# Order of the matmuls and semaphore waits in the first half of the first input-projection piece on the tensor engine

A Trainium2 kernel in raw Bass, reviewed for correctness before it was run.

## The reference

~~~python
import math
import jax, jax.numpy as jnp
from jax import lax
import numpy as np
D_MODEL = 1024
BATCH = 1
SEQ = 256
DEPTH = 1
HEAD_DIM = 64
A_Q_HEADS = D_MODEL // HEAD_DIM
A_KV_HEADS = A_Q_HEADS // 4
A_HALF_WINDOW = 128
B_GROUPS = ((128, 1), (512, 4), (2048, 16))
B_HEADS_PER_GROUP = 4
B_N_HEADS = B_HEADS_PER_GROUP * len(B_GROUPS)
TOTAL_BIAS_HEADS = A_Q_HEADS + B_N_HEADS
N_BUCKETS = 32
MAX_DISTANCE = 1024
N_EXPERTS = 32
TOP_K = 4
D_FF = D_MODEL
SWIGLU_LIMIT = 7.0
SWIGLU_ALPHA = 1.702
EPS = 1e-5
NEG_INF = -1e30
A_Q_W = A_Q_HEADS * HEAD_DIM
A_KV_W = A_KV_HEADS * HEAD_DIM
B_QKV_W = B_N_HEADS * HEAD_DIM
B_OUT_W = B_HEADS_PER_GROUP * HEAD_DIM
IN_WIDTHS = (A_Q_W, A_KV_W, A_KV_W, B_QKV_W, B_QKV_W, B_QKV_W, D_MODEL, D_MODEL)
IN_WIDTH = sum(IN_WIDTHS)
kernel_name = "hybrid_gated_window_dilated_attn_moe"
def rmsnorm(x, g):
    xf = x.astype(jnp.float32)
    y = xf * lax.rsqrt(jnp.mean(xf * xf, axis=-1, keepdims=True) + EPS)
    return (y * g.astype(jnp.float32)).astype(x.dtype)
def t5_buckets(rel):
    half = N_BUCKETS // 2
    max_exact = half // 2
    ret = np.where(rel > 0, half, 0)
    n = np.abs(rel)
    large = max_exact + (np.log(np.maximum(n, 1) / max_exact)
                         / np.log(MAX_DISTANCE / max_exact) * (half - max_exact)).astype(np.int32)
    large = np.minimum(large, half - 1)
    return (ret + np.where(n < max_exact, n, large)).astype(np.int32)
def banded_attention(q, k, v, half_window, dilation, bias_table, sink, valid_len):
    n, L, hkv, g, dh = q.shape
    W = half_window
    nb = L // W
    qb = q.reshape(n, nb, W, hkv, g, dh)
    def band(t):
        tp = jnp.pad(t, ((0, 0), (W, W), (0, 0), (0, 0))).reshape(n, nb + 2, W, hkv, dh)
        return jnp.concatenate([tp[:, :-2], tp[:, 1:-1], tp[:, 2:]], axis=2)
    kb, vb = band(k), band(v)
    off = np.arange(3 * W)[None, :] - W - np.arange(W)[:, None]
    kpos = np.arange(nb)[:, None] * W + np.arange(3 * W)[None, :] - W
    mask = (np.abs(off) <= W)[None] & ((kpos >= 0) & (kpos < valid_len))[:, None, :]
    bias = bias_table[t5_buckets(off * dilation)].astype(jnp.float32)
    bias = jnp.transpose(bias, (2, 0, 1)).reshape(hkv, g, 1, W, 3 * W)
    s = jnp.einsum('nbqhgd,nbkhd->nhgbqk', qb, kb).astype(jnp.float32) * (dh ** -0.5) + bias
    s = jnp.where(mask, s, NEG_INF)
    m = jnp.max(s, axis=-1, keepdims=True)
    if sink is not None:
        sk = sink.astype(jnp.float32).reshape(hkv, g, 1, 1, 1)
        m = jnp.maximum(m, sk)
    p = jnp.exp(s - m)
    denom = jnp.sum(p, axis=-1, keepdims=True)
    if sink is not None:
        denom = denom + jnp.exp(sk - m)
    out = jnp.einsum('nhgbqk,nbkhd->nbqhgd', p / denom, vb.astype(jnp.float32)).astype(q.dtype)
    lse = (m + jnp.log(denom))[..., 0]
    return out.reshape(n, L, hkv, g, dh), lse.reshape(n, hkv, g, L)
def windowed_gqa(q, k, v, sinks, rel_bias):
    b, s = q.shape[:2]
    qg = q.reshape(b, s, A_KV_HEADS, A_Q_HEADS // A_KV_HEADS, HEAD_DIM)
    out, _ = banded_attention(qg, k, v, A_HALF_WINDOW, 1, rel_bias[:, :A_Q_HEADS], sinks, s)
    return out.reshape(b, s, A_Q_W)
def dilated_attention(q, k, v, rel_bias):
    b, s = q.shape[:2]
    H = B_HEADS_PER_GROUP
    outs, lses = [], []
    for gi, (window, dil) in enumerate(B_GROUPS):
        hw = window // (2 * dil)
        L = s // dil
        Lp = -(-L // hw) * hw
        def to_sub(t):
            t = t.reshape(b, L, dil, H, HEAD_DIM).transpose(0, 2, 1, 3, 4).reshape(b * dil, L, H, HEAD_DIM)
            return jnp.pad(t, ((0, 0), (0, Lp - L), (0, 0), (0, 0)))
        c0 = A_Q_HEADS + gi * H
        o, l = banded_attention(to_sub(q[:, :, gi])[:, :, :, None], to_sub(k[:, :, gi]), to_sub(v[:, :, gi]),
                                hw, dil, rel_bias[:, c0:c0 + H], None, L)
        o = o[:, :L, :, 0].reshape(b, dil, L, H, HEAD_DIM).transpose(0, 2, 1, 3, 4).reshape(b, s, H, HEAD_DIM)
        l = l[:, :, 0, :L].reshape(b, dil, H, L).transpose(0, 3, 1, 2).reshape(b, s, H)
        outs.append(o)
        lses.append(l)
    w = jax.nn.softmax(jnp.stack(lses, axis=0), axis=0)
    y = jnp.sum(w[..., None] * jnp.stack(outs, axis=0).astype(jnp.float32), axis=0)
    return y.astype(q.dtype).reshape(b, s, B_OUT_W)
def moe(h, router_w, router_b, w_gate, b_gate, w_up, b_up, w_down, b_down):
    b, s, d = h.shape
    hf = h.reshape(b * s, d)
    logits = (hf @ router_w + router_b).astype(jnp.float32)
    top_val, top_idx = lax.top_k(logits, TOP_K)
    probs = jax.nn.softmax(top_val, axis=-1)
    combine = jnp.sum(jax.nn.one_hot(top_idx, N_EXPERTS, dtype=jnp.float32) * probs[..., None], axis=1)
    y = jnp.zeros((b * s, d), jnp.float32)
    for e in range(N_EXPERTS):
        gate = jnp.minimum(hf @ w_gate[e] + b_gate[e], SWIGLU_LIMIT)
        up = jnp.clip(hf @ w_up[e] + b_up[e], -SWIGLU_LIMIT, SWIGLU_LIMIT)
        act = gate * jax.nn.sigmoid(SWIGLU_ALPHA * gate) * (up + 1.0)
        y = y + combine[:, e:e + 1] * (act @ w_down[e] + b_down[e])
    return y.astype(h.dtype).reshape(b, s, d)
def setup_inputs(seed: int = 0) -> dict:
    key = jax.random.key(seed)
    ks = jax.random.split(key, 20)
    nrm = jax.random.normal
    f32 = jnp.float32
    Ly = DEPTH
    return {
        "x": nrm(ks[0], (BATCH, SEQ, D_MODEL), f32),
        "norm_mix": 1.0 + 0.02 * nrm(ks[1], (Ly, D_MODEL), f32),
        "w_in": nrm(ks[2], (Ly, D_MODEL, IN_WIDTH), f32) * D_MODEL ** -0.5,
        "b_in": 0.02 * nrm(ks[3], (Ly, IN_WIDTH), f32),
        "sinks": 0.5 * nrm(ks[4], (Ly, A_Q_HEADS), f32),
        "rel_bias": 0.2 * nrm(ks[5], (N_BUCKETS, TOTAL_BIAS_HEADS), f32),
        "w_branch_a": nrm(ks[6], (Ly, A_Q_W, D_MODEL), f32) * A_Q_W ** -0.5,
        "w_branch_b": nrm(ks[7], (Ly, B_OUT_W, D_MODEL), f32) * B_OUT_W ** -0.5,
        "w_out": nrm(ks[8], (Ly, D_MODEL, D_MODEL), f32) * D_MODEL ** -0.5,
        "norm_ffn": 1.0 + 0.02 * nrm(ks[9], (Ly, D_MODEL), f32),
        "router_w": nrm(ks[10], (Ly, D_MODEL, N_EXPERTS), f32) * D_MODEL ** -0.5,
        "router_b": 0.01 * nrm(ks[11], (Ly, N_EXPERTS), f32),
        "w_gate": nrm(ks[12], (Ly, N_EXPERTS, D_MODEL, D_FF), f32) * D_MODEL ** -0.5,
        "b_gate": 0.01 * nrm(ks[13], (Ly, N_EXPERTS, D_FF), f32),
        "w_up": nrm(ks[14], (Ly, N_EXPERTS, D_MODEL, D_FF), f32) * D_MODEL ** -0.5,
        "b_up": 0.01 * nrm(ks[15], (Ly, N_EXPERTS, D_FF), f32),
        "w_down": nrm(ks[16], (Ly, N_EXPERTS, D_FF, D_MODEL), f32) * D_FF ** -0.5,
        "b_down": 0.01 * nrm(ks[17], (Ly, N_EXPERTS, D_MODEL), f32),
        "norm_final": 1.0 + 0.02 * nrm(ks[18], (D_MODEL,), f32),
    }
def reference(x, norm_mix, w_in, b_in, sinks, rel_bias, w_branch_a, w_branch_b, w_out,
              norm_ffn, router_w, router_b, w_gate, b_gate, w_up, b_up, w_down, b_down, norm_final):
    b, s, _ = x.shape
    split_points = [int(c) for c in np.cumsum(IN_WIDTHS)[:-1]]
    for layer in range(DEPTH):
        h = rmsnorm(x, norm_mix[layer])
        proj = h @ w_in[layer] + b_in[layer]
        qa, ka, va, qb, kb, vb, ga, gb = jnp.split(proj, split_points, axis=-1)
        ya = windowed_gqa(qa.reshape(b, s, A_Q_HEADS, HEAD_DIM),
                          ka.reshape(b, s, A_KV_HEADS, HEAD_DIM),
                          va.reshape(b, s, A_KV_HEADS, HEAD_DIM),
                          sinks[layer], rel_bias)
        grp = (b, s, len(B_GROUPS), B_HEADS_PER_GROUP, HEAD_DIM)
        yb = dilated_attention(qb.reshape(grp), kb.reshape(grp), vb.reshape(grp), rel_bias)
        merged = (jax.nn.sigmoid(ga) * (ya @ w_branch_a[layer])
                  + jax.nn.sigmoid(gb) * (yb @ w_branch_b[layer]))
        x = x + merged @ w_out[layer]
        h2 = rmsnorm(x, norm_ffn[layer])
        x = x + moe(h2, router_w[layer], router_b[layer], w_gate[layer], b_gate[layer],
                    w_up[layer], b_up[layer], w_down[layer], b_down[layer])
    return rmsnorm(x, norm_final)
_drawn_inputs = setup_inputs
def setup_inputs(seed=0):
    import zlib
    import numpy as np
    out = dict(_drawn_inputs(seed))
    spreads = {}
    factors = {'sinks': 64.0,
     'b_gate': 25.131,
     'b_up': 36.86,
     'b_down': 24.117,
     'norm_final': 24.43,
     'norm_mix': 2.826,
     'router_b': 4.802}
    for name, (base, spread) in spreads.items():
        noise = np.random.default_rng([zlib.crc32(name.encode()), seed]).standard_normal(out[name].shape)
        drawn = base * np.exp(spread * noise) if base else spread * noise
        out[name] = __import__('jax').numpy.asarray(drawn.astype(out[name].dtype))
    for name, factor in factors.items():
        out[name] = (out[name] * factor).astype(out[name].dtype)
    return out
~~~

## The kernel before

This version passed the check below.

Parts that the change does not touch are left out, as marked.

~~~python
from contextlib import ExitStack
import numpy as np
import concourse.bass as bass
from concourse import mybir
F32 = mybir.dt.float32
F32R = mybir.dt.float32r
I32 = mybir.dt.int32
ALU = mybir.AluOpType
ACT = mybir.ActivationFunctionType
AX = mybir.AxisListType
P = 128
BANK = 512
S, D = 256, 1024
TT = S // P
KC = D // P
DH = 64
QA, KVA = 16, 4
HB, NG = 4, 3
DILATION = (1, 4, 16)
B_HALF = 64
A_HALF = 128
NU = QA + HB * NG
BUCKETS, MAX_DISTANCE = 32, 1024
E, TOPK = 32, 4
CAP = 64
PASSES = S // CAP
FAR = 1000.0
LIMIT, ALPHA, EPS, NEG = 7.0, 1.702, 1e-5, -1e30
SCALE = DH ** -0.5
T_QA, T_KA, T_VA, T_QB, T_KB, T_VB, T_GA, T_GB, T_END = np.cumsum(
    [0, QA * DH, KVA * DH, KVA * DH, HB * NG * DH, HB * NG * DH, HB * NG * DH, D, D]) // P
IN_WIDTH = int(T_END) * P
SLOT = 2 * D
PIECE = SLOT // KC
Q_A, K_A, V_A, Q_B, K_B, V_B, GATE_A, GATE_B, W_B = (int(t) * P // PIECE for t in (
    T_QA, T_KA, T_VA, T_QB, T_KB, T_VB, T_GA, T_GB, T_END))
W_A = W_B + 1
W_OUT = W_A + D // PIECE
N_PIECES = W_OUT + D // PIECE
RAW, SPLIT = 5, 3
QUADS = KC // 2
# ... lines 42 to 60 left out
def build(nc, io, out, scratch):
# ... lines 62 to 64 left out
    GROUPS = len(groups)
    N_GATE = W_B - GATE_A
    ctx = ExitStack()
    def sem(name):
        return ctx.enter_context(nc.semaphore(name))
# ... lines 70 to 76 left out
    with ctx:
        psum = ctx.enter_context(nc.psum_tensor("psum", [P, 8 * BANK], F32))
# ... lines 79 to 84 left out
        piece_lo = place("piece_lo", [P, SPLIT, SLOT], F32R)
        hT_lo = place("hT_lo", [P, KC, S], F32R)
        square = place("square_sb", [P, 4, P])
        ident, tri, ones, slots = (square[:, i, :] for i in range(4))
# ... lines 89 to 95 left out
        at_hT = here[0]
        hT_hi = place("hT_hi", [P, KC, S], F32R)
        at_qk = here[0]
        qaT = place("qaT", [P, QA // 2, S])
# ... lines 100 to 114 left out
        STATS = 5
# ... lines 116 to 183 left out
        slot_places += [at_last + i * SLOT * 4 for i in range(3)] + [at_router, at_h2T]
        assert at_last + 3 * SLOT * 4 <= at_probsT and len(slot_places) == 5 * QUADS
        slot = [nc.alloc_sbuf_tensor_at(f"slot{i}", [P, 2, D], F32, offset=at) for i, at in enumerate(slot_places)]
        square_in, rows_in, table_in, gu_rows_in, sinks_in = (sem(n) for n in (
# ... lines 188 to 190 left out
        raw_in = [sem(f"raw_in{i}") for i in range(RAW)]
        hi_done, lo_done, piece_up = sem("hi_done"), sem("lo_done"), sem("piece_up")
        sumsq_done, vec, x2_up = sem("sumsq_done"), sem("vec"), sem("x2_up")
        inverse_done, root_done = sem("inverse_done"), sem("root_done")
        h_done, columns_up, columns_done, table_up, table_done = (sem(n) for n in (
            "h_done", "columns_up", "columns_done", "table_up", "table_done"))
        gu_bias_up, gu_bias_done, hT_up, hT_hi_done, hT_lo_done = (sem(n) for n in (
            "gu_bias_up", "gu_bias_done", "hT_up", "hT_hi_done", "hT_lo_done"))
        table_out = sem("table_out")
        window_in = [sem(f"window_in{i}") for i in range(2)]
# ... lines 201 to 229 left out
        PROJ, SCORE, TURN, PV = (0, 1), (2, 3), (4, 5), (6, 7)
        MIX = {4: 2, 0: 3, 1: 0, 2: 1, 3: 2}
        GU_BIAS, COLUMNS, TABLE = 3, 6, 7
        WIDE = 4
        GU, GATHER, DOWN, Y = 0, 2, 3, 4
        LOGITS, RANKS = 0, 1
# ... lines 236 to 239 left out
        def _(sp):
            def load_piece(p):
                if p >= RAW:
                    sp.wait_ge(lo_done, p - RAW + 1)
                dst = raw[:, p % RAW, :]
                if p < W_B:
# ... lines 246 to 292 left out
            for i in range(RAW):
                sp.wait_ge(lo_done, N_PIECES - RAW + 1 + i)
                load_first(3 + i)
            sp.wait_ge(piece_up, W_OUT + 1)
# ... lines 297 to 346 left out
        def _(act):
            roots = [0]
            def root(at, n):
                roots[0] += 1
                act.wait_ge(inverse_done, roots[0])
                nc.scalar.activation(stats[:, at:at + n], stats[:, at:at + n], ACT.Sqrt).then_inc(root_done, 1)
            def split_hi(p):
                if p >= N_PIECES:
                    return
                act.wait_ge(raw_in[p % RAW], 16 * (p // RAW + 1))
                if p >= SPLIT:
                    act.wait_ge(piece_up, p - SPLIT + 1)
                nc.scalar.copy(piece_hi[:, p % SPLIT, :], raw[:, p % RAW, :]).then_inc(hi_done, 1)
            def load_table(i, function):
                nc.scalar.activation(unused[:, i:i + 1], one[:, :], function)
            act.wait_ge(one_done, 1)
            load_table(0, ACT.Sqrt)
            for tt in range(TT):
                act.wait_ge(x_in[tt], 16)
                nc.scalar.activation(h[:, tt, :], x_sb[:, tt, :], ACT.Square,
                                     accum_out=stats[:, tt:tt + 1]).then_inc(sumsq_done, 1)
            for tt in range(TT):
                root(tt, 1)
            split_hi(0)
            act.wait_ge(columns_done, 1)
            for c in range(KC):
                if c % 2 == 0:
                    act.wait_ge(hT_up, c // 2 + 1)
                g = int(T_END) + c
                nc.scalar.activation(hT_hi[:, c, :], bank(2 + c // 2)[:, (c % 2) * S:(c % 2 + 1) * S], ACT.Copy,
                                     scale=columns[:, g:g + 1]).then_inc(hT_hi_done, 1)
            for p in range(1, SPLIT):
                split_hi(p)
            for p in range(GATE_A):
                if p == 1:
                    act.wait_ge(table_done, 1)
                    act.dma_start(scratch, table).then_inc(table_out, 16)
                act.wait_ge(piece_up, p + 1)
                src = bank(PROJ[p % 2]).rearrange("p (k s) -> p k s", k=2)
                if V_A <= p < Q_B or p >= V_B:
                    dst = va[:, :, :] if p < Q_B else vb[:, :, (p - V_B) * PIECE:(p - V_B + 1) * PIECE]
                    nc.scalar.copy(dst, src).then_inc(qkv_copied, 1)
                else:
                    for k in range(2):
                        t = 2 * p + k
                        if K_A <= p < V_A:
                            g = 2 * (t - int(T_KA))
                            for half in range(2):
                                r = slice(half * DH, (half + 1) * DH)
                                last = nc.scalar.activation(kaT[r, g + half, :], src[r, k, :], ACT.Identity,
                                                            bias=columns[r, t:t + 1])
                            continue
                        if p < K_A:
                            dst = qaT[:, t, ::-1]
                        elif p < K_B:
                            dst = qbT[:, t - int(T_QB), ::-1]
                        else:
                            dst = kbT[:, t - int(T_KB), :]
                        last = nc.scalar.activation(dst, src[:, k, :], ACT.Identity, bias=columns[:, t:t + 1])
                    last.then_inc(qkv_copied, 1)
                split_hi(p + SPLIT)
            def copy_turned(n):
                if n >= 2:
                    act.wait_ge(pv_up, n - 1)
                for i, u in enumerate(range(first_unit[n], first_unit[n + 1])):
                    act.wait_ge(turned_up, u + 1)
                    nc.scalar.copy(probsT[:, n % 2, i].rearrange("p a b c -> p (a b c)"),
                                   bank(TURN[u % 2])).then_inc(turned_copied, 1)
            def exps(n):
                kind, heads = groups[n]
                act.wait_ge(peaks_done, n + 1)
                if kind == "A":
                    for i in range(2):
                        for iq in range(2):
                            c = 2 * i + iq
                            v = probs[:, n % 3, i, iq, :]
                            nc.scalar.activation(v, v, ACT.Exp, bias=minus_peak[:, n % STATS, c:c + 1],
                                                 accum_out=den[:, n % STATS, c:c + 1]).then_inc(exps_done, 1)
                    act.wait_ge(sinks_sub, n - HB + 1)
                    v = sink_exp[:, n % STATS, :]
                    nc.scalar.activation(v, v, ACT.Exp).then_inc(sinks_done, 1)
                else:
                    for iq in range(2):
                        v = probs[:, n % 3, :, iq, :]
                        nc.scalar.activation(v, v, ACT.Exp, bias=minus_peak[:, n % STATS, iq:iq + 1],
                                             accum_out=den[:, n % STATS, iq:iq + 1]).then_inc(exps_done, 2)
            exps(0)
            for n in range(GROUPS):
                if n + 1 < GROUPS:
                    exps(n + 1)
                copy_turned(n)
                if n < N_GATE:
                    split_hi(GATE_A + n + SPLIT)
            def mix_hi(i):
                k = list(MIX)[i]
                act.wait_ge(mixT_up, i + 1)
                nc.scalar.copy(mixT_hi[:, 2 * k:2 * k + 2, ::-1],
                               bank(MIX[k]).rearrange("p (c s) -> p c s", c=2)).then_inc(mixT_hi_done, 1)
            def gate(i):
                v = gates[:, i].rearrange("p f s -> p (f s)")
                nc.scalar.activation(v, v, ACT.Sigmoid).then_inc(gates_done, 1)
            for i in range(3):
                mix_hi(i)
            act.wait_ge(pv_up, GROUPS)
            act.dma_start(gu_rows[:, 0, :], io["b_gate"][0]).then_inc(gu_rows_in, 16)
            act.dma_start(gu_rows[:, 1, :], io["b_up"][0]).then_inc(gu_rows_in, 16)
            act.dma_start(gain_ffn[:, :], io["norm_ffn"].to_broadcast([P, D])).then_inc(moe_in, 16)
            act.dma_start(router[:, :, :], io["router_w"][0].rearrange("(c p) e -> p c e", p=P)).then_inc(moe_in, 16)
            act.dma_start(router_row[:, :], io["router_b"]).then_inc(moe_in, 16)
            act.dma_start(down_bias[:, :], io["b_down"][0]).then_inc(moe_in, 16)
            mix_hi(3)
            act.wait_ge(gate_copied, N_GATE)
            gate(1)
            mix_hi(4)
            act.dma_start(x_sb[:, :, :], io["x"][0].rearrange("(t p) d -> p t d", p=P)).then_inc(x_again, 16)
            gate(0)
            act.wait_ge(gu_bias_up, 1)
            nc.scalar.copy(gu_bias[:, :, :, :].rearrange("p e c j -> p (c j) e"),
                           bank(GU_BIAS).rearrange("p (k e) -> p k e", e=E)).then_inc(gu_bias_done, 1)
            split_hi(W_B + SPLIT)
            for m in range(W_OUT - W_A):
                act.wait_ge(sum_done, m + 1)
                nc.scalar.copy(mergedT_hi[:, 2 * m:2 * m + 2, :].rearrange("p c s -> p (c s)"),
                               products[:, m % 2, :]).then_inc(merged_hi_done, 1)
                split_hi(W_A + m + SPLIT)
            split_hi(N_PIECES - 1)
            load_table(1, ACT.Sqrt)
            for tt in range(TT):
                act.wait_ge(x2_up, tt + 1)
                nc.scalar.activation(squares[:, tt, :], bank(Y + 2 * tt, 2), ACT.Square,
                                     accum_out=stats[:, 8 + tt:9 + tt]).then_inc(sumsq_done, 1)
                root(8 + tt, 1)
            act.dma_start(gain_final[:, :], io["norm_final"].unsqueeze(0).to_broadcast([P, D])).then_inc(gain_in, 16)
            for tt in range(TT):
                act.wait_ge(h2T_up, 2 * tt + 1)
                nc.scalar.copy(h2T[:, 0:KC // 2, tt * P:(tt + 1) * P],
                               bank(2 * tt).rearrange("p (c s) -> p c s", s=P)).then_inc(h2T_left, 1)
            for tt in range(TT):
                act.wait_ge(shift_done, 1)
                nc.scalar.activation(weights[:, tt, :], logits[:, tt, :], ACT.Exp,
                                     bias=few[:, tt:tt + 1]).then_inc(exp_done, 1)
            def copy_gathered(it):
                act.wait_ge(gather_up, it + 1)
                nc.scalar.copy(xT[:, :, :].rearrange("p c s -> p (c s)"), bank(GATHER)).then_inc(xT_done, 1)
            act.wait_ge(gather_half, 1)
            nc.scalar.copy(xT[:, 0:KC // 2, :].rearrange("p c s -> p (c s)"),
                           bank(GATHER)[:, 0:BANK // 2]).then_inc(xT_half, 1)
            act.wait_ge(gather_up, 1)
            nc.scalar.copy(xT[:, KC // 2:, :].rearrange("p c s -> p (c s)"),
                           bank(DOWN)[:, 0:BANK // 2]).then_inc(xT_done, 1)
            act.wait_ge(weightT_up, 1)
            nc.scalar.copy(weightT[:, :], bank(DOWN)[0:E, 0:S]).then_inc(weightT_done, 1)
            act.wait_ge(passes_done, 1)
            n_passes = act.value_load(further[0:1, 0:1], min_val=0, max_val=PASSES - 1) + 1
            load_table(2, ACT.Sigmoid)
            with act.Fori(0, n_passes) as p:
                with act.Fori(0, E) as e:
                    it = p * E + e
                    act.wait_ge(gu_half, it + 1)
                    nc.scalar.copy(gu[:, 0:BANK], bank(GU)).then_inc(gu_left, 1)
                    for half in range(2):
                        f = slice(half * KC // 2, (half + 1) * KC // 2)
                        act.wait_ge(gate_done, 2 * it + half + 1)
                        nc.scalar.activation(sig[:, f, :], gate_c[:, f, :], ACT.Sigmoid, scale=ALPHA).then_inc(sig_done, 1)
                    copy_gathered(it + 1)
                    act.wait_ge(down_used, it * QUADS + QUADS)
                    nc.scalar.copy(y_half[:, :], bank(DOWN)).then_inc(y_copied, 1)
            load_table(3, ACT.Sqrt)
            for tt in range(TT):
                act.wait_ge(y_up, tt + 1)
                nc.scalar.activation(h2[:, tt, :], bank(Y + 2 * tt, 2), ACT.Square,
                                     accum_out=stats[:, 16 + tt:17 + tt]).then_inc(sumsq_done, 1)
                root(16 + tt, 1)
        @block.tensor
        def _(pe):
            mm, tr = nc.tensor.matmul, nc.tensor.transpose
            def mm3(o, a_hi, a_lo, b_hi, b_lo, first, last, **more):
                mm(o, a_hi, b_hi, start=first, stop=False, **more)
                mm(o, a_hi, b_lo, start=False, stop=False, **more)
                return mm(o, a_lo, b_hi, start=False, stop=last, **more)
            pe.wait_ge(square_in, 16)
            pe.wait_ge(rows_in, 32)
            nr = int(T_END) + KC
            tr(bank(COLUMNS)[:, 0:nr], rows[:, :], ident[0:nr, 0:nr]).then_inc(columns_up, 1)
            for tt in range(TT):
                pe.wait_ge(h_done, tt + 1)
                for c in range(KC):
                    last = tr(bank(2 + c // 2)[:, (c % 2) * S + tt * P:(c % 2) * S + (tt + 1) * P],
                              h[:, tt, c * P:(c + 1) * P], ident)
                    if tt == TT - 1 and c % 2:
                        last.then_inc(hT_up, 1)
            def project(p):
                pe.wait_ge(lo_done, p + 1)
                if p >= 2:
                    pe.wait_ge(qkv_copied, min(p - 1, GATE_A))
                if p - 1 > GATE_A:
                    pe.wait_ge(gate_copied, p - 1 - GATE_A)
                hi = piece_hi[:, p % SPLIT, :].rearrange("p (c n) -> p c n", c=KC)
                lo = piece_lo[:, p % SPLIT, :].rearrange("p (c n) -> p c n", c=KC)
                values = V_A <= p < Q_B or V_B <= p < GATE_A
                for k in range(2):
                    o = bank(PROJ[p % 2])[:, k * S:(k + 1) * S]
                    r = slice(k * P, (k + 1) * P)
                    for c in range(KC):
                        if p == 0 and k == 0:
                            pe.wait_ge(hT_lo_done, c + 1)
                        if values:
                            last = mm3(o, hT_hi[:, c, r], hT_lo[:, c, r], hi[:, c, :], lo[:, c, :], c == 0, False)
                        else:
                            last = mm3(o, hi[:, c, r], lo[:, c, r], hT_hi[:, c, :], hT_lo[:, c, :], c == 0, c == KC - 1)
                    if values:
                        pe.wait_ge(sinks_in, 48)
                        r0 = 0 if p < Q_B else (1 + p - V_B) * PIECE
                        last = mm(o, ones[0:1, :], value_bias[0:1, r0:r0 + PIECE], start=False, stop=True)
                last.then_inc(piece_up, 1)
            def scores(n, some):
                kind, heads = groups[n]
                if n == HB:
                    pe.wait_ge(keys_done, 1)
                for i, head in list(enumerate(heads))[some]:
                    u = first_unit[n] + i
                    if u >= 2:
                        pe.wait_ge(logits_done, u - 1)
                    if kind == "A":
                        r = slice((head % 2) * DH, (head % 2 + 1) * DH)
                        q, k = qaT[r, head // 2, :], kaT[r, head // (QA // KVA), :]
                    else:
                        hb = n
                        r = slice((hb % 2) * DH, (hb % 2 + 1) * DH)
                        q, k = qbT[r, 2 * i + hb // 2, :], kbT[r, 2 * i + hb // 2, :]
                    for iq in range(2):
                        last = mm(bank(SCORE[u % 2])[:, iq * S:(iq + 1) * S], q[:, iq * P:(iq + 1) * P], k,
                                  start=True, stop=True)
                    last.then_inc(scores_up, 1)
            def turn(n):
                pe.wait_ge(exps_done, 4 * (n + 1))
                for i in range(len(groups[n][1])):
                    u = first_unit[n] + i
                    if u >= 2:
                        pe.wait_ge(turned_copied, u - 1)
                    for jt in range(TT):
                        for iq in range(2):
                            at = (jt * 2 + iq) * P
                            last = tr(bank(TURN[u % 2])[:, at:at + P], probs[:, n % 3, i, iq, jt * P:(jt + 1) * P], ident)
                    last.then_inc(turned_up, 1)
            def weigh(n):
                kind, heads = groups[n]
                pe.wait_ge(turned_copied, first_unit[n + 1])
                if n >= 2:
                    pe.wait_ge(mix_done, n - 1)
                for iq in range(2):
                    if kind == "A":
                        for i, head in enumerate(heads):
                            o = bank(PV[n % 2])[:, (iq * 2 + i) * DH:(iq * 2 + i + 1) * DH]
                            kv = head // (QA // KVA)
                            for jt in range(TT):
                                last = mm(o, probsT[:, n % 2, i, jt, iq, :], va[:, jt, kv * DH:(kv + 1) * DH],
                                          start=jt == 0, stop=jt == TT - 1)
                    else:
                        o = bank(PV[n % 2])[:, iq * 2 * DH:iq * 2 * DH + DH]
                        for g in range(NG):
                            col = (g * HB + n) * DH
                            for jt in range(TT):
                                last = mm(o, probsT[:, n % 2, g, jt, iq, :], vb[:, jt, col:col + DH],
                                          start=g == 0 and jt == 0, stop=g == NG - 1 and jt == TT - 1)
                last.then_inc(pv_up, 1)
            def turn_mix(k):
                for c in (2 * k, 2 * k + 1):
                    for tt in range(TT):
                        src = x_sb[:, tt, c * P:(c + 1) * P] if c < KC else yb[:, tt, (c - KC) * P:(c - KC + 1) * P]
                        last = tr(bank(MIX[k])[:, (c % 2) * S + tt * P:(c % 2) * S + (tt + 1) * P], src, ident)
                last.then_inc(mixT_up, 1)
            FIRST, REST = slice(0, 2), slice(2, None)
            project(0)
            pe.wait_ge(table_in, 48)
            mm(bank(TABLE)[0:NU, :], rel_sb, onehot, start=True, stop=True).then_inc(table_up, 1)
            for p in range(1, V_B):
                project(p)
            pe.wait_ge(qkv_copied, V_B)
            scores(0, FIRST)
            project(V_B)
            scores(0, REST)
            scores(1, slice(0, 1))
            project(V_B + 1)
            scores(1, slice(1, None))
            for p in range(V_B + 2, GATE_A):
                project(p)
            for n in range(GROUPS):
                if n + 2 < GROUPS:
                    scores(n + 2, FIRST)
                if n < N_GATE:
                    project(GATE_A + n)
                if n + 2 < GROUPS:
                    scores(n + 2, REST)
                turn(n)
                if n >= 1:
                    weigh(n - 1)
            pe.wait_ge(logits_done, first_unit[GROUPS])
            pe.wait_ge(gate_copied, N_GATE)
            pe.wait_ge(mix_done, HB + 4)
            for k in (4, 0, 1):
                turn_mix(k)
            weigh(GROUPS - 1)
            pe.wait_ge(mix_done, HB + 6)
            turn_mix(2)
            def parts(p, c):
                pe.wait_ge(lo_done, p + 1)
                return (piece_hi[:, p % SPLIT, :].rearrange("p (c n) -> p c n", c=c),
                        piece_lo[:, p % SPLIT, :].rearrange("p (c n) -> p c n", c=c))
            hi, lo = parts(W_B, 2)
            pe.wait_ge(mixT_lo_done, 1)
            for f in range(KC):
                if f == KC // 2:
                    pe.wait_ge(mix_done, GROUPS)
                    turn_mix(3)
                    pe.wait_ge(gu_rows_in, 32)
                    pe.wait_ge(mixT_lo_done, 2)
                    for c in range(KC):
                        for j in range(2):
                            at = (c * 2 + j) * E
                            last = tr(bank(GU_BIAS)[:, at:at + E], gu_rows[:, j, c * P:(c + 1) * P], ident[0:E, 0:E])
                    last.then_inc(gu_bias_up, 1)
                for c in range(2):
                    o = psum[:, WIDE * BANK + f * S:WIDE * BANK + (f + 1) * S]
                    r = slice(f * P, (f + 1) * P)
                    last = mm3(o, hi[:, c, r], lo[:, c, r], mixT_hi[:, KC + c, :], mixT_lo[:, KC + c, :], c == 0, c == 1)
            last.then_inc(piece_up, 1)
            pe.wait_ge(mixT_lo_done, 5)
            for m in range(W_OUT - W_A):
                hi, lo = parts(W_A + m, KC)
                if m >= 2:
                    pe.wait_ge(products_done, m - 1)
                for k in range(2):
                    r = slice(k * P, (k + 1) * P)
                    for c in range(KC):
                        last = mm3(bank(PROJ[m % 2])[:, k * S:(k + 1) * S], hi[:, c, r], lo[:, c, r],
                                   mixT_hi[:, c, :], mixT_lo[:, c, :], c == 0, c == KC - 1)
                last.then_inc(piece_up, 1)
            pe.wait_ge(branch_b_done, 4)
            pe.wait_ge(x_again, 16)
            for tt in range(TT):
                for nb in range(2):
                    mm(bank(Y + 2 * tt + nb), ident, x_sb[:, tt, nb * BANK:(nb + 1) * BANK], start=True, stop=False,
                       skip_group_check=True)
            for m in range(N_PIECES - W_OUT):
                hi, lo = parts(W_OUT + m, 2)
                pe.wait_ge(merged_lo_done, m + 1)
                for tt in range(TT):
                    for k in range(2):
                        c = 2 * m + k
                        r = slice(tt * P, (tt + 1) * P)
                        for nb in range(2):
                            cols = slice(nb * BANK, (nb + 1) * BANK)
                            last = mm3(bank(Y + 2 * tt + nb), mergedT_hi[:, c, r], mergedT_lo[:, c, r],
                                       hi[:, k, cols], lo[:, k, cols], False, False, skip_group_check=True)
                    if W_OUT + m == N_PIECES - 1:
                        last.then_inc(x2_up, 1)
                if W_OUT + m < N_PIECES - 1:
                    last.then_inc(piece_up, 1)
            def keep_clock(to, n):
                for _ in range(n):
                    mm(bank(to), ident, h2[:, 0, 0:BANK], start=True, stop=True)
            for tt in range(TT):
                if tt == 1:
                    keep_clock(3, 2)
                for c in range(KC):
                    if c % 4 == 0:
                        pe.wait_ge(h2_done, 2 * tt + c // 4 + 1)
                    last = tr(bank(2 * tt + c // 4)[:, (c % 4) * P:(c % 4 + 1) * P], h2[:, tt, c * P:(c + 1) * P], ident)
                    if c % 4 == 3:
                        last.then_inc(h2T_up, 1)
            pe.wait_ge(moe_in, 64)
            for tt in range(TT):
                o = bank(LOGITS)[:, tt * E:(tt + 1) * E]
                pe.wait_ge(h2T_left, tt + 1)
                for c in range(KC):
                    if c == KC // 2:
                        pe.wait_ge(h2T_right, tt + 1)
                    mm(o, h2T[:, c, tt * P:(tt + 1) * P], router[:, c, :], start=c == 0, stop=False)
                last = mm(o, ones[0:1, :], router_row[0:1, :], start=False, stop=True)
            last.then_inc(logits_up, 1)
            keep_clock(GATHER, 4)
            pe.wait_ge(chosen_done, 1)
            mm(bank(RANKS)[:, 0:E], tri, chosen[:, 0, :], start=True, stop=True)
            mm(bank(RANKS)[:, E:2 * E], ones, chosen[:, 0, :], start=True, stop=False)
            mm(bank(RANKS)[:, E:2 * E], tri, chosen[:, 1, :], start=False, stop=True)
            mm(bank(RANKS)[:, 2 * E:3 * E], ones, chosen[:, 0, :], start=True, stop=False)
            mm(bank(RANKS)[:, 2 * E:3 * E], ones, chosen[:, 1, :], start=False, stop=True).then_inc(rank_up, 1)
            def gather(it, halves=False):
                pe.wait_ge(pick_done, it + 1)
                for c in range(KC):
                    o = bank(GATHER)[:, c * CAP:(c + 1) * CAP]
                    if halves and c >= KC // 2:
                        o = bank(DOWN)[:, (c - KC // 2) * CAP:(c - KC // 2 + 1) * CAP]
                    for tt in range(TT):
                        last = mm(o, h2[:, tt, c * P:(c + 1) * P], pick[:, tt, :], start=tt == 0, stop=tt == TT - 1)
                    if halves and c == KC // 2 - 1:
                        last.then_inc(gather_half, 1)
                last.then_inc(gather_up, 1)
# ... lines 746 to 751 left out
            def add_to_tokens(tt):
                for half in range(2):
                    r = slice(half * CAP, (half + 1) * CAP)
                    last = mm(bank(Y + 2 * tt + half), spreadT[r, tt * P:(tt + 1) * P], y_half[r, :],
                              start=False, stop=False, skip_group_check=True)
                return last
            def turn_gate_up(it, half):
# ... lines 759 to 761 left out
                last.then_inc(guT_up, 1)
            def step(it, turn, b, first=False, final=False):
                if first:
                    pe.wait_ge(xT_half, 1)
                else:
                    pe.wait_ge(xT_done, it + 1)
                for q in range(QUADS):
                    if final and q == 1:
                        pe.wait_ge(weightT_done, 1)
                        for tt in range(TT):
                            for nb in range(2):
                                mm(bank(Y + 2 * tt + nb), weightT[:, tt * P:(tt + 1) * P],
                                   down_bias[:, nb * BANK:(nb + 1) * BANK], start=False, stop=False,
                                   skip_group_check=True)
                    if final and q == 2:
                        pe.wait_ge(y_copied, it)
                        pe.wait_ge(spreadT_done, it)
                        for tt in range(TT):
                            add_to_tokens(tt)
                        pe.wait_ge(pick_done, it + 2)
                        mm(bank(GATHER)[:, 0:CAP], h2[:, 0, 0:P], pick[:, 0, :], start=True,
                           stop=True).then_inc(gather_up, 1)
                    if first:
# ... lines 785 to 787 left out
                    else:
                        gate, up = gate_w[b][q], up_w[b][q]
                        pe.wait_ge(gate_in[b][q], 16 * turn)
                        pe.wait_ge(up_in[b][q], 16 * turn)
                    if first and q == QUADS // 2:
                        pe.wait_ge(xT_done, 1)
                        pe.wait_ge(weight_done, 1)
# ... lines 795 to 797 left out
                    for nb, c in [(0, 0), (0, 1), (1, 0), (1, 1)]:
                        k = 2 * q + c
                        cols = slice(nb * BANK, (nb + 1) * BANK)
                        mm(bank(GU + nb)[0:CAP, :], xT[:, k, :], gate[:, c, cols],
                           start=k == 0, stop=k == KC - 1)
                        last = mm(bank(GU + nb)[CAP:P, :], xT[:, k, :], up[:, c, cols],
                                  start=k == 0, stop=k == KC - 1)
                        if q == QUADS - 1 and (nb, c) == (0, 1):
                            last.then_inc(gu_half, 1)
                    last.then_inc(gu_used, 1)
                turn_gate_up(it, 0)
                if not first and not final:
                    pe.wait_ge(y_copied, it)
                    pe.wait_ge(spreadT_done, it)
                    add_to_tokens(0)
                turn_gate_up(it, 1)
                if not first and not final:
                    add_to_tokens(1)
                if not final:
                    gather(it + 1)
                for q in range(QUADS):
# ... lines 819 to 827 left out
                    for c in range(2):
                        k = 2 * q + c
                        for half in range(2):
                            last = mm(bank(DOWN)[half * CAP:(half + 1) * CAP, :], hidden[:, k, :],
                                      down[:, c, half * BANK:(half + 1) * BANK], start=k == 0, stop=k == KC - 1)
                    last.then_inc(down_used, 1)
# ... lines 834 to 847 left out
        def _(dve):
# ... lines 849 to 861 left out
            def split_lo(p):
                if p >= N_PIECES:
                    return
                dve.wait_ge(hi_done, p + 1)
                v.tensor_tensor(piece_lo[:, p % SPLIT, :], raw[:, p % RAW, :],
                                piece_hi[:, p % SPLIT, :].bitcast(F32), ALU.subtract).then_inc(lo_done, 1)
            v.memset(one[:, :], 1.0).then_inc(one_done, 1)
            for tt in range(TT):
# ... lines 870 to 875 left out
            for c in range(KC):
                dve.wait_ge(hT_hi_done, 2 * (c // 2) + 2)
                g = int(T_END) + c
                v.scalar_tensor_tensor(hT_lo[:, c, :], bank(2 + c // 2)[:, (c % 2) * S:(c % 2 + 1) * S],
                                       columns[:, g:g + 1], hT_hi[:, c, :].bitcast(F32), ALU.mult,
                                       ALU.subtract).then_inc(hT_lo_done, 1)
            def copy_gates(p):
                dve.wait_ge(piece_up, p + 1)
# ... lines 884 to 1089 left out
INPUTS = ["x", "norm_mix", "w_in", "b_in", "sinks", "rel_bias", "w_branch_a", "w_branch_b", "w_out", "norm_ffn",
          "router_w", "router_b", "w_gate", "b_gate", "w_up", "b_up", "w_down", "b_down", "norm_final"]
def kernel(**inputs):
    import concourse.bacc as bacc
    from concourse.bass_utils import run_bass_kernel_spmd
    nc = bacc.Bacc("TRN2", target_bir_lowering=False, num_devices=1)
    given = {name: np.ascontiguousarray(inputs[name]) for name in INPUTS}
    given.update(constants())
    arrays, io = {}, {}
    for name, a in given.items():
        arrays[f"in_{name}"] = a
        io[name] = nc.dram_tensor(f"in_{name}", a.shape, mybir.dt.from_np(a.dtype), kind="ExternalInput").ap()
    out = nc.dram_tensor("out", (1, S, D), F32, kind="ExternalOutput").ap()
    scratch = nc.dram_tensor("bias_table", (NU, 2 * S), F32, kind="Internal").ap()
# ... lines 1104 to 1107 left out
~~~

## The change

The first projection used to wait for both halves of the hi/lo split of the weight piece before its first matmul, and for each low part of the transposed activations before the first matmul of that chunk. The change starts the tensor engine sooner. For output half 0 of piece 0 it issues all eight hi×hi products as each `hT_hi` chunk arrives. It then adds the weight-low products once `lo_done` is met, and the activation-low products as `hT_lo` chunks arrive. The same 24 products go into the same PSUM accumulation, so only their order and the waits differ.

~~~diff
--- before.py
+++ after.py
@@ -535,9 +535,10 @@
                               h[:, tt, c * P:(c + 1) * P], ident)
                     if tt == TT - 1 and c % 2:
                         last.then_inc(hT_up, 1)
             def project(p):
-                pe.wait_ge(lo_done, p + 1)
+                if p > 0:
+                    pe.wait_ge(lo_done, p + 1)
                 if p >= 2:
                     pe.wait_ge(qkv_copied, min(p - 1, GATE_A))
                 if p - 1 > GATE_A:
                     pe.wait_ge(gate_copied, p - 1 - GATE_A)
@@ -546,11 +547,21 @@
                 values = V_A <= p < Q_B or V_B <= p < GATE_A
                 for k in range(2):
                     o = bank(PROJ[p % 2])[:, k * S:(k + 1) * S]
                     r = slice(k * P, (k + 1) * P)
+                    if p == 0 and k == 0:
+                        pe.wait_ge(hi_done, 1)
+                        for c in range(KC):
+                            pe.wait_ge(hT_hi_done, c + 1)
+                            mm(o, hi[:, c, r], hT_hi[:, c, :], start=c == 0, stop=False)
+                        pe.wait_ge(lo_done, 1)
+                        for c in range(KC):
+                            mm(o, lo[:, c, r], hT_hi[:, c, :], start=False, stop=False)
+                        for c in range(KC):
+                            pe.wait_ge(hT_lo_done, c + 1)
+                            mm(o, hi[:, c, r], hT_lo[:, c, :], start=False, stop=c == KC - 1)
+                        continue
                     for c in range(KC):
-                        if p == 0 and k == 0:
-                            pe.wait_ge(hT_lo_done, c + 1)
                         if values:
                             last = mm3(o, hT_hi[:, c, r], hT_lo[:, c, r], hi[:, c, :], lo[:, c, :], c == 0, False)
                         else:
                             last = mm3(o, hi[:, c, r], lo[:, c, r], hT_hi[:, c, :], hT_lo[:, c, :], c == 0, c == KC - 1)
~~~

## The check

The check is the build for the chip, then a run in the instruction-level simulator with its race detector on. The run must end, and the outputs must be finite and agree with the reference within bounds. The ways it can end:

A. it passes
B. a data race: two accesses to the same memory (SBUF, PSUM or DRAM) that nothing orders, a PSUM bank conflict among them
C. a semaphore race: a wait that different increments can meet, or an increment or clear that is not ordered with a wait and can change what the wait sees
D. deadlock or hang: instructions wait on each other for ever, whether the build finds the cycle, the simulator stops, or the run times out
E. NaN or inf turns up in an output or on the way
F. wrong values: finite, but they differ from the reference by more than the check allows
G. a read of memory that was never written or still holds another tile's data, or an access out of bounds
H. the build refuses the kernel: no space, an operand or instruction that the hardware rules do not allow, or a check of the builder such as low-precision accumulation
I. the chip stops the program with an error

## The review, before the run

Only `project(0)` with `k == 0` takes the new path. The risk is that the matmuls now issue earlier than a removed wait used to allow.

**Weight high part.** `piece_hi[:, 0, :]` is written by ScalarE in `split_hi(0)`, which ends in `.then_inc(hi_done, 1)`. The tensor engine now runs `pe.wait_ge(hi_done, 1)` before reading it. In the code shown ScalarE alone raises `hi_done`, once per piece and in order, so value 1 means piece 0. The next writer of this slot is `split_hi(3)`, which waits for `piece_up` to reach 1. The last matmul of `k == 1` raises that. Safe.

**Activation high part.** `hT_hi[:, c, :]` is written by ScalarE in the order c = 0..7, each with `.then_inc(hT_hi_done, 1)`. The new wait is `hT_hi_done >= c + 1` before chunk c, which is exact. Previously this ordering came indirectly through VectorE and `hT_lo_done`; now it is direct. VectorE reads `hT_hi` at the same time, which is two reads.

**Low parts.** `pe.wait_ge(lo_done, 1)` stands before the first use of `lo`. `hT_lo_done >= c + 1` stands before each use of `hT_lo[:, c, :]`. At the end of the block the tensor engine has seen `hi_done` 1, `hT_hi_done` 8, `lo_done` 1 and `hT_lo_done` 8. `k == 1` of piece 0 can therefore run `mm3` with no wait of its own. Pieces p ≥ 1 keep `lo_done >= p + 1`, and the order on the tensor engine covers `hT_lo`.

**PSUM.** The output is `bank(PROJ[0])`, bank 0, columns 0–255. The earlier transposes use bank 6 (`COLUMNS`) and banks 2–5. ScalarE and VectorE read banks 2–5 while this runs, so the earlier start brings no shared bank. VectorE reads one of those banks only after `hT_hi_done >= 2 * (c // 2) + 2`, which is unchanged. Banks 2 and 3 are next overwritten by `scores`, behind `qkv_copied`. That depends on `piece_up` 1, hence on all eight `hT_lo` reads. Safe.

**Accumulation flags.** Of the 24 matmuls, `start` is set only on the first hi×hi (c = 0). `stop` is set only on the last hi×lo (c = 7). Nothing is interleaved in bank 0. The `k == 1` start then clears the bank's written-bits but not its data. The Trainium skill's PSUM page says so, and the `k == 0` group is finished by then. The old code had the same sequence.

**Deadlock.** ScalarE runs `split_hi(0)` before the `hT_hi` loop. That loop needs `hT_up`, raised by transposes issued before `project(0)`, and `columns_done`, which needs `columns_up` from a still earlier transpose. The VectorE lines between are not shown, so `split_lo(0)` may come before or after the `hT_lo` loop. Either order works: both need only ScalarE increments that do not depend on `project(0)`.

**Control flow.** `continue` skips the `if values:` block, but piece 0 is a query piece, so `values` is false. `last` is set by `k == 1`, so `last.then_inc(piece_up, 1)` still fires exactly once.

**Shapes and dtypes.** `hi[:, c, r]` is 128×128 and `hT_hi[:, c, :]` is 128×256. Both are F32R, as in `mm3`. The output is 256 columns of one bank.

**Numerics.** The terms are hi·hi, lo·hi and hi·lo, the same three that `mm3` forms. Only the fp32 summation order differs.

**Semaphore sharing.** The new waits on `hi_done` and `hT_hi_done` only add a reader; a wait consumes nothing.

The place that deserves least trust is the early read of `piece_hi` and `hT_hi` without the old `lo_done` gate. Direct waits on both producers close it.

Chances: A 95%, B 1.5%, C 0.5%, D 1%, E 0.3%, F 0.7%, G 0.4%, H 0.5%, I 0.1%.

Forecast: A.

## The result

The version passed the check.

## Which parts matter

Each of these was run through the same check:

- the change without its part at lines 539 to 539 (from `pe.wait_ge(lo_done, p + 1)`) of the kernel before: passed the check
- the change without its part at lines 550 to 552 (from `for c in range(KC):`) of the kernel before: passed the check

## Why

The change moves the first matmuls of `project(0)` ahead of two old gates. It holds because each gate is replaced by a wait on the true producer.

**Weight high part.** `piece_hi[:, 0, :]` is written in `split_hi(0)`, whose copy carries `.then_inc(hi_done, 1)`. The tensor engine runs `pe.wait_ge(hi_done, 1)` before its first read. ScalarE also issues `split_hi(0)` before its `hT_hi` loop, so the first `hT_hi_done` increment comes later on the same engine.

**Activation high part.** Each of the eight ScalarE writes adds one to `hT_hi_done`, in the order of c. `pe.wait_ge(hT_hi_done, c + 1)` stands before the matmul that reads chunk c. The old code had this order only indirectly: VectorE waited on `hT_hi_done` and then raised `hT_lo_done`. With `hT_lo` moved to the third loop, that path no longer covers the first loop. Leaving out the direct wait would remove the plain ordering of those reads (not run).

**Weight low part.** `pe.wait_ge(lo_done, 1)` precedes the second loop, the first reader of `lo`. No `hT_lo_done` wait comes before that loop.

**The runs with a part left out.** With line 539 kept as it was, the new block starts only after `lo_done` reaches 1. That passed, so `lo_done` 1 does not depend on any of these matmuls.

With lines 550 to 552 kept as they were, `project(0)` has no wait on `lo_done` at all. Its first `mm3` reads `lo` behind `hT_lo_done >= 1` alone. That passed too. The likely reason is that VectorE issues `split_lo(0)` before its `hT_lo` loop, so the later increment covers the earlier write. The place of that call is in lines left out, so this is inferred. The full version does not rest on it.

Neither part therefore needs the other to pass. The runs do not show that any single wait inside the new block is needed, since none was removed alone.

**Later readers.** The block ends with `hi_done` 1, `hT_hi_done` 8, `lo_done` 1 and `hT_lo_done` 8 all met. The `k == 1` half and every later piece follow on the same engine, and pieces p ≥ 1 still wait on `lo_done`.

**Accumulation.** The 24 matmuls form one group in columns 0–255 of bank 0: `start=c == 0` in the first loop only, `stop=c == KC - 1` in the third only. Repeating `start=c == 0` in the second loop would have lost all eight hi×hi products, because a start clears the written-bits and overwrites (Trainium skill, "PSUM — Partial Sum Buffer"; not run here). The three product kinds are those of `mm3`, so only the summation order changes, and the passing check shows the result stayed within bounds.

**Banks.** The early matmuls write bank 0, while ScalarE and VectorE read banks 2 to 5.

**Exit of the block.** `continue` skips the value-bias code, which piece 0 does not use. The `k == 1` half sets `last`, so `piece_up` rises once.

## On a chip

The check gives no chip timing, so whether the earlier start shortens a run on hardware is open; no measurement is shown. For correctness, each new read waits on an increment attached to the producing instruction, and the Trainium skill's "PSUM — Partial Sum Buffer" says such increments fire on completion; no chip run is shown.

## The review in hindsight

The forecast was right. The deciding step was the count at the end of the new block: "the tensor engine has seen `hi_done` 1, `hT_hi_done` 8, `lo_done` 1 and `hT_lo_done` 8". It shows that the `k == 1` half, which has no wait of its own, is covered. That each moved gate has a direct replacement before the first read is shown by the paragraphs on the high parts and the low parts.

The review also treated the hidden place of `split_lo(0)` properly, by arguing that either order is free of deadlock instead of assuming one. The run without the new block later pointed to one of the two, `split_lo(0)` before the `hT_lo` loop. The verdict on the full version did not need to know it.

The spot named as least trusted, the early read of `piece_hi` and `hT_hi`, is where the old transitive cover really was dropped. No flaw of substance was found.

## What to carry to other kernels

When a wait is moved later so that an engine can start sooner, list every buffer that wait covered, including those covered only through another engine's chain, and find what orders each before its first read or write in the new place. Then check that code after the reordered block, which relied on the old waits, still follows all of them. When one accumulation is split into several loops, keep a single start on the first matmul and a single stop on the last, and check that no other group starts in the same PSUM bank and partitions in between. A variant that passes with a wait missing may be leaning on program order elsewhere, so it does not show that the buffer needs no ordering.
